# A change to a kernel

A Trainium2 kernel in Tile. Each change is traced through the code before it is run; then its result is given, and at the end why.

## The inputs

From the reference program:

~~~python
D_MODEL = 1024
BATCH = 1
SEQ = 256
DEPTH = 2
DA_HEADS = 4
DA_HEAD_DIM = 64
DA_WIDTH = DA_HEADS * 2 * DA_HEAD_DIM
MLA_HEADS = 4
MLA_Q_RANK = 256
MLA_KV_RANK = 128
MLA_NOPE_DIM = 64
MLA_ROPE_DIM = 32
MLA_V_DIM = 128
ROPE_THETA = 10000.0
AB_IN_WIDTH = 3 * DA_WIDTH + MLA_Q_RANK + MLA_KV_RANK + MLA_ROPE_DIM
AB_MIX_WIDTH = DA_WIDTH + MLA_HEADS * MLA_V_DIM
DIL_HEADS = 16
DIL_HEAD_DIM = 64
DIL_PATTERNS = ((128, 1), (512, 4), (2048, 16))
DIL_Q_BLOCK = 64
Q_BLOCK = 128
MOE_GROUPS = 4
MOE_EXPERTS_PER_GROUP = 8
MOE_EXPERTS = MOE_GROUPS * MOE_EXPERTS_PER_GROUP
MOE_TOP_K = 2
MOE_HIDDEN = 512
MOE_BLOCK = 256
N_EVEN = (DEPTH + 1) // 2
N_ODD = DEPTH // 2
DEEPNORM_ALPHA = (2 * DEPTH) ** 0.25
DEEPNORM_BETA = (8 * DEPTH) ** -0.25
NORM_EPS = 1e-5
kernel_name = 'hybrid_diff_mla_dilated_hmoe_encoder'
_drawn_inputs = setup_inputs
def setup_inputs(seed: int = 0) -> dict:
    key = jax.random.key(seed)
    ks = iter(jax.random.split(key, 32))
    def nrm(shape, scale):
        return jax.random.normal(next(ks), shape, jnp.float32) * scale
    def gain(shape):
        return 1.0 + nrm(shape, 0.02)
    d = D_MODEL
    dil_w = DIL_HEADS * DIL_HEAD_DIM
    return {
        'x': nrm((BATCH, SEQ, d), 1.0),
        'w_in_ab': nrm((N_EVEN, d, AB_IN_WIDTH), d ** -0.5),
        'lam_q1': nrm((N_EVEN, DA_HEAD_DIM), 0.1),
        'lam_k1': nrm((N_EVEN, DA_HEAD_DIM), 0.1),
        'lam_q2': nrm((N_EVEN, DA_HEAD_DIM), 0.1),
        'lam_k2': nrm((N_EVEN, DA_HEAD_DIM), 0.1),
        'diff_norm_g': gain((N_EVEN, 2 * DA_HEAD_DIM)),
        'mla_q_norm_g': gain((N_EVEN, MLA_Q_RANK)),
        'w_uq': nrm((N_EVEN, MLA_Q_RANK, MLA_HEADS * (MLA_NOPE_DIM + MLA_ROPE_DIM)), MLA_Q_RANK ** -0.5),
        'mla_kv_norm_g': gain((N_EVEN, MLA_KV_RANK)),
        'w_ukv': nrm((N_EVEN, MLA_KV_RANK, MLA_HEADS * (MLA_NOPE_DIM + MLA_V_DIM)), MLA_KV_RANK ** -0.5),
        'w_out_ab': nrm((N_EVEN, AB_MIX_WIDTH, d), AB_MIX_WIDTH ** -0.5 * DEEPNORM_BETA),
        'w_in_c': nrm((N_ODD, d, 3 * dil_w), d ** -0.5),
        'w_out_c': nrm((N_ODD, dil_w, d), dil_w ** -0.5 * DEEPNORM_BETA),
        'ln_mix_g': gain((DEPTH, d)),
        'ln_mix_b': nrm((DEPTH, d), 0.02),
        'moe_w_group': nrm((DEPTH, d, MOE_GROUPS), d ** -0.5),
        'moe_b_group': nrm((DEPTH, MOE_GROUPS), 0.01),
        'moe_w_route': nrm((DEPTH, d, MOE_EXPERTS), d ** -0.5),
        'moe_b_route': nrm((DEPTH, MOE_EXPERTS), 0.01),
        'moe_w_gate': nrm((DEPTH, MOE_EXPERTS, d, MOE_HIDDEN), d ** -0.5),
        'moe_w_up': nrm((DEPTH, MOE_EXPERTS, d, MOE_HIDDEN), d ** -0.5),
        'moe_w_down': nrm((DEPTH, MOE_EXPERTS, MOE_HIDDEN, d), MOE_HIDDEN ** -0.5 * DEEPNORM_BETA),
        'ln_ffn_g': gain((DEPTH, d)),
        'ln_ffn_b': nrm((DEPTH, d), 0.02),
    }
def setup_inputs(seed=0):
    import zlib
    import numpy as np
    out = dict(_drawn_inputs(seed))
    spreads = {}
    factors = {'lam_k2': 4.88,
     'diff_norm_g': 24.793,
     'mla_q_norm_g': 8.0,
     'mla_kv_norm_g': 8.0,
     'moe_b_group': 30.519,
     'moe_b_route': 15.868}
    for name, (base, spread) in spreads.items():
        noise = np.random.default_rng([zlib.crc32(name.encode()), seed]).standard_normal(out[name].shape)
        drawn = base * np.exp(spread * noise) if base else spread * noise
        out[name] = __import__('jax').numpy.asarray(drawn.astype(out[name].dtype))
    for name, factor in factors.items():
        out[name] = (out[name] * factor).astype(out[name].dtype)
    return out
~~~

## The kernel

This version passes the check below. Parts that the changes do not touch are left out, as marked.

~~~python
import math
from contextlib import ExitStack
import concourse.bass as bass
import concourse.tile as tile
from concourse import mybir
from concourse._compat import with_exitstack
F32 = mybir.dt.float32
F32R = mybir.dt.float32r
BF16 = mybir.dt.bfloat16
I32 = mybir.dt.int32
AF = mybir.ActivationFunctionType
OP = mybir.AluOpType
AX = mybir.AxisListType
PSUM = bass.MemoryType.PSUM
D = 1024
T = 256
KK = D // 128
HID = 512
GROUPS = 4
PER_GROUP = 8
EXPERTS = GROUPS * PER_GROUP
CAP = 64
SMALL = 32
FIXED = 4
HEAVY = 4
SORTED = EXPERTS - FIXED
BLOCKS = [(2, i) for i in range(0, FIXED + HEAVY, 2)]
BLOCKS += [(4, i) for i in range(FIXED + HEAVY, EXPERTS, 4)]
MAX_EXTRA = (2 * T) // (SMALL + 1)
ALPHA = (2 * 2) ** 0.25
EPS = 1e-5
LAM_INIT = 0.8 - 0.6 * math.exp(-0.3 * 0)
NEG = -1.0e30
RING = 18
PT_BUFS = 3
E_BUFS = 5
WH_BUFS = 3
LOOP_AFTER = len(BLOCKS) - 2
PIECE = 2048
AHEAD = 99
CLOCK = 43
LATE = 1, 11
WO_ORDER = (0, 4, 1, 5, 2, 6, 3, 7), tuple(range(8))
CLOCK_START = 32
CLOCK_NEXT = 60
CLOCK_LAST = 18
DA_SLOPES = [(2.0 ** (-8.0 / 4)) ** (i + 1) for i in range(4)]
DIL_SLOPES = [(2.0 ** (-8.0 / 16)) ** (i + 1) for i in range(16)]
DA_SCALE = 64.0 ** -0.5
MLA_SCALE = 96.0 ** -0.5
DIL_SCALE = 64.0 ** -0.5
C_ID, C_COS, C_IOTA, C_D32, C_LT8, C_END = 0, 128, 384, 448, 480, 544
@with_exitstack
def trunk(ctx, tc, xT_d, x_d, wab_d, wla_d, wuq_d, wukv_d, woab_d, wc_d, wocd, wr_d, rb_d, gate_d, up_d, down_d,
          pv_d, lnrow_d, lam_d, const_d, tri_d, strip_d, out_d):
    nc = tc.nc
    cst = ctx.enter_context(tc.tile_pool(name="cst", bufs=1))
    ring = ctx.enter_context(tc.tile_pool(name="ring", bufs=RING))
    keep = ctx.enter_context(tc.tile_pool(name="keep", bufs=1))
    small = ctx.enter_context(tc.tile_pool(name="small", bufs=2))
    ps = ctx.enter_context(tc.tile_pool(name="ps", bufs=8, space=PSUM))
    def bank(name):
        return ps.tile([128, 512], F32, tag="bank", name=name)
    def piece(src, name):
        t = ring.tile([128, PIECE], F32, tag="w", name=name)
        nc.sync.dma_start(t, src)
        return t
    def piece_parts(parts, name):
        t = ring.tile([128, PIECE], F32, tag="w", name=name)
        for o, src in parts:
            nc.sync.dma_start(t[:, o:o + src.shape[-1]], src)
        return t
    def copy(i, out, in_):
        if i % 2:
            nc.scalar.activation(out, in_, AF.Copy)
        else:
            nc.vector.tensor_copy(out, in_)
    eps = cst.tile([128, 1], F32, name="eps")
    nc.vector.memset(eps, EPS)
    ones_b = cst.tile([128, 128], BF16, name="ones_b")
    nc.vector.memset(ones_b, 1.0)
    zero_b = cst.tile([128, 128], BF16, name="zero_b")
    nc.vector.memset(zero_b, 0.0)
    ones_f = cst.tile([128, 128], F32, name="ones_f")
    nc.vector.memset(ones_f, 1.0)
    nc.scalar.preload_act_table_set("natural_log_exp_and_others")
    def keep_clock(b, n):
        for i in range(n):
            nc.tensor.matmul(b[:, 0:128], lhsT=ones_b, rhs=ones_b, start=True, stop=True)
    keep_clock(bank("clk0"), CLOCK_START)
    xT = ring.tile([128, KK, T], F32, tag="w", name="xT0")
    la_w = [ring.tile([128, PIECE], F32, tag="w", name=f"wla{j}") for j in range(2)]
    for a, n in ((0, 1), (1, 1), (2, 2), (4, 2), (6, 2)):
        nc.sync.dma_start(xT[:, a:a + n], xT_d[:, a:a + n])
        o = a % 4 * 448
        nc.sync.dma_start(la_w[a // 4][:, o:o + n * 448], wla_d[:, a * 448:(a + n) * 448])
    pv = cst.tile([128, pv_d.shape[1]], F32, name="pv")
    nc.sync.dma_start(pv, pv_d)
    con = cst.tile([128, C_END], F32, name="con")
    tri = small.tile([128, 128], F32, name="tri_f", bufs=1)
    rb = cst.tile([128, 2, 36], F32, name="rb")
    wr = cst.tile([128, 2, KK, 36], F32, name="wr")
    xn_res = keep.tile([128, 2, D], F32, tag="x", name="x0")
    def load_late():
        nc.sync.dma_start(tri, tri_d)
        nc.sync.dma_start(rb, rb_d.partition_broadcast(128))
        nc.sync.dma_start(wr, wr_d)
        for c in range(2):
            nc.sync.dma_start(xn_res[:, c], x_d[c])
    ident = con[:, C_ID:C_ID + 128]
    cosin = con[:, C_COS:C_COS + 256]
    iota = con[:, C_IOTA:C_IOTA + CAP]
    desc32 = con[:, C_D32:C_D32 + 32]
    lower8 = con[:, C_LT8:C_LT8 + 64].rearrange("p (a b) -> p a b", a=8)
    tri_b = cst.tile([128, 128], BF16, name="tri_b")
    def rstd_of(out, mean_sq, n):
        nc.scalar.activation(out, mean_sq, AF.Ln, bias=eps)
        nc.scalar.activation(out, out, AF.Exp, scale=-0.5)
    marks = {}
    def bias_strip(b, which):
        with ExitStack() as order:
            if "made" in marks:
                order.enter_context(tc.issue_after(marks["made"].ins))
            marks["strip"] = nc.gpsimd.dma_start(b, strip_d[which])
        return b
    def softmax_rows(pool, score, strip, scale, name):
        e = pool.tile([128, 2, T], F32, tag="e", name="e" + name, bufs=E_BUFS)
        st = pool.tile([128, 4], F32, tag="st", name="st" + name, bufs=8)
# ... lines 129 to 142 left out
    def transposed(pool, p, name, i):
        pt = bank("pt" + name)
        ptv = pt.rearrange("p (k q) -> p k q", k=2)
        for c in range(2):
            for k in range(2):
                nc.tensor.transpose(ptv[:, k, c * 128:(c + 1) * 128], p[:, c, k * 128:(k + 1) * 128], ident)
        s = pool.tile([128, 2, T], F32, tag="pT", name="pT" + name, bufs=PT_BUFS)
        copy(i, s, ptv)
        return s
    def split_into(parts, src, low=nc.vector):
        high = nc.scalar.activation(parts[0], src, AF.Copy)
        marks["split"] = high, low.tensor_tensor(parts[1], src, parts[0].bitcast(F32), op=OP.subtract)
    def split(pool, src, name):
        parts = [pool.tile([128] + list(src.shape[1:]), F32R, tag=t, name=name + t, bufs=WH_BUFS) for t in ("wh", "wl")]
        split_into(parts, src)
        return parts
    def mm3(out, lhs, rhs, first, last):
        nc.tensor.matmul(out, lhsT=lhs[0], rhs=rhs[0], start=first, stop=False)
        nc.tensor.matmul(out, lhsT=lhs[0], rhs=rhs[1], start=False, stop=False)
        nc.tensor.matmul(out, lhsT=lhs[1], rhs=rhs[0], start=False, stop=last)
    class Jobs:
        def __init__(self):
            self.todo, self.made = [], []
        def put(self, prep, run):
            self.todo.append((prep, run))
        def next(self):
            while len(self.made) < 2 and self.todo:
                prep, run = self.todo.pop(0)
                self.made.append((prep(), run))
            made, run = self.made.pop(0)
            run(made)
    class OutProj:
        def __init__(self, pool, o, w_tiles, order):
            self.pool, self.o, self.w, self.order = pool, o, w_tiles, order
            self.acc, self.done = None, [[0, 0], [0, 0]]
        def prep(self, kk):
            i = self.order.index(kk)
            v = self.w[i // 2][:, i % 2 * 1024:i % 2 * 1024 + 1024]
            return [split(self.pool, v[:, h * 512:(h + 1) * 512], f"wo{kk}{h}") for h in range(2)]
        def prep_piece(self, j):
            parts = [keep.tile([128, PIECE], F32R, tag=t, name=f"wo{j}{t}") for t in ("r", "xT")]
            with tc.issue_after(marks["exp"].ins):
                for i in range(4):
                    split_into([p[:, i * 512:(i + 1) * 512] for p in parts], self.w[j][:, i * 512:(i + 1) * 512],
                               nc.gpsimd)
            return {self.order[2 * j + k]: [[p[:, (2 * k + h) * 512:(2 * k + h + 1) * 512] for p in parts] for h in range(2)]
                    for k in range(2)}
        def run(self, kk, w, cs=(0, 1), hs=(0, 1)):
            if self.acc is None:
                self.acc = [[bank(f"mix{c}{h}") for h in range(2)] for c in range(2)]
            for c in cs:
                sl = slice(c * 128, (c + 1) * 128)
                for h in hs:
                    n = self.done[c][h]
                    mm3(self.acc[c][h], [p[:, kk, sl] for p in self.o], w[h], n == 0, n == KK - 1)
                    self.done[c][h] += 1
        def keep_last(self, kks, ws):
            self.last = [(kk, ws[kk]) for kk in kks]
            return self
        def finish(self, c, h):
            for kk, w in self.last:
                self.run(kk, w, (c,), (h,))
            return self.acc[c][h]
    def load_rows(which):
        gb = keep.tile([128, 2, D], F32, tag="gb", name=f"gb{which}")
        for j in range(2):
            nc.gpsimd.dma_start(gb[:, j], lnrow_d[which, j:j + 1, :].partition_broadcast(128))
        return gb
    def moments(stt, c, which):
        mv = small.tile([128, 4], F32, tag="mv", name=f"mv{which}{c}")
        nc.vector.bn_aggr(mv[:, 0:2], stt)
        nc.vector.tensor_scalar(mv[:, 3:4], mv[:, 0:1], -1.0, None, op0=OP.mult)
        rstd_of(mv[:, 2:3], mv[:, 1:2], 1)
        nc.scalar.activation(mv[:, 3:4], mv[:, 3:4], AF.Copy, scale=mv[:, 2:3])
        return mv
    def stats(c, which):
        return small.tile([128, 2, 6], F32, tag="bn", name=f"bn{which}{c}")
    def carried(r, name):
        accs = {}
        for h in range(2):
            for c in range(2):
                accs[c, h] = bank(f"fin{name}{c}{h}")
                nc.tensor.matmul(accs[c, h], lhsT=ident, rhs=r[:, c, h * 512:(h + 1) * 512], start=True, stop=False)
        return accs
    def moments_of(accs, which):
        stt = [stats(c, which) for c in range(2)]
        mv = small.tile([128, 4, 2], F32, tag="mv2", name=f"mv2{which}")
        for h in range(2):
            for c in range(2):
                nc.vector.bn_stats(stt[c][:, h], accs[c, h])
        for c in range(2):
            nc.vector.bn_aggr(mv[:, 0:2, c], stt[c])
        rstd_of(mv[:, 2], mv[:, 1], 1)
        nc.vector.scalar_tensor_tensor(mv[:, 3], mv[:, 0], -1.0, mv[:, 2], op0=OP.mult, op1=OP.mult)
        return [[mv[:, i, c:c + 1] for i in range(4)] for c in range(2)]
    def centred(out, acc, mv):
        nc.scalar.activation(out, acc, AF.Identity, bias=mv[3], scale=mv[2])
    def scaled(out, r, mv):
        for h in range(2):
            sl = slice(h * 512, (h + 1) * 512)
            nc.vector.tensor_scalar(out[:, sl], r[:, sl], mv[:, 0:1], mv[:, 2:3], op0=OP.subtract, op1=OP.mult)
    def gcol(which, kk):
        g0 = 8 + 16 * which + kk
        return pv[:, g0:g0 + 1], pv[:, g0 + 8:g0 + 9]
    def affine_col(i, out, src, which, kk):
        g, bb = gcol(which, kk)
        if i:
            return nc.scalar.activation(out, src, AF.Identity, bias=bb, scale=g)
        return nc.vector.tensor_scalar(out, src, g, bb, op0=OP.mult, op1=OP.add)
    def columns(out, r, c, k4, which):
        b = bank(f"tr{which}{c}{k4}")
        for k in range(4):
            kk = 4 * k4 + k
            nc.tensor.transpose(b[:, k * 128:(k + 1) * 128], r[:, c, kk * 128:(kk + 1) * 128], ident)
        nc.scalar.activation(out, b.rearrange("p (k t) -> p k t", k=4), AF.Copy)
    def affine_rows(x, gb):
        made = [nc.gpsimd.tensor_tensor(x[:, c], x[:, c], gb[:, j], op=op)
                for c in range(2) for j, op in enumerate((OP.mult, OP.add))]
        return made[0], made[2]
    def affine_from(r, x, gb):
        for c in range(2):
            nc.vector.tensor_tensor(r[:, c], x[:, c], gb[:, 0], op=OP.mult)
            nc.vector.tensor_tensor(r[:, c], r[:, c], gb[:, 1], op=OP.add)
    def behind(later, earlier):
        tc.add_manual_dep(later.ins, earlier.ins.name,
                          mybir.DependencyInfo(mybir.DependencyClass.Sync, mybir.DependencyReason.DATA), reason="behind")
    wrb = cst.tile([128, KK, 36], F32, name="wrb")
    wsum = cst.tile([128, 72], F32, name="wsum")
# ... lines 271 to 285 left out
    def mixer_norm(pool, op, x_in, r, layer):
        which = 2 * layer
        clk = bank(f"clk{layer}")
        keep_clock(clk, 1)
        lg_ps = []
        rT = [pool.tile([128, KK, 128], F32, tag=f"y{c}", name=f"rT{layer}{c}", bufs=1) for c in range(2)]
        stt = [stats(c, which) for c in range(2)]
        mvs = []
        def residual(c, h):
            sl = slice(h * 512, (h + 1) * 512)
            nc.vector.scalar_tensor_tensor(r[:, c, sl], x_in[:, c, sl], ALPHA, op.finish(c, h),
                                           op0=OP.mult, op1=OP.add)
            marks["res"] = nc.vector.bn_stats(stt[c][:, h], r[:, c, sl])
        def turned(c, k4):
            columns(rT[c][:, 4 * k4:4 * k4 + 4], r, c, k4, which)
        def logits(c, k4):
            if k4 == 0:
                lg_ps.append(bank(f"lg{layer}{c}"))
            for kk in range(4 * k4, 4 * k4 + 4):
                last = nc.tensor.matmul(lg_ps[c][:, 0:36], lhsT=rT[c][:, kk], rhs=wr[:, layer, kk],
                                        start=kk == 0, stop=kk == KK - 1)
            return last
        residual(0, 0)
        residual(0, 1)
        mvs.append(moments(stt[0], 0, which))
        turned(0, 0)
        turned(0, 1)
        residual(1, 0)
        turned(1, 0)
        residual(1, 1)
        logits(0, 0)
        turned(1, 1)
        logits(0, 1)
        mvs.append(moments(stt[1], 1, which))
        logits(1, 0)
        return lg_ps, mvs, logits(1, 1), clk
    def normalised(out, r, mvs):
        for c in range(2):
            for h in range(2):
                sl = slice(h * 512, (h + 1) * 512)
                centred(out[:, c, sl], r[:, c, sl], [mvs[c][:, i:i + 1] for i in range(4)])
    def route(pool, lg_ps, mvs, layer):
        v = nc.vector
        def t(shape, name, dt=F32):
            return pool.tile([128] + shape, dt, tag="rt_" + name, name=f"{name}{layer}", bufs=1)
        lg, gsel, f8, r8 = t([2, 36], "lg"), t([2, 4], "gsel"), t([2, 8], "f8"), t([2, 8], "r8")
        key, cmax, gd = t([2, 32], "key"), t([2], "cmax"), t([2], "gd")
        M = t([2, 32], "M", BF16)
        rk = [bank(f"rk{layer}{c}") for c in range(2)]
        def groups(a):
            return a.rearrange("p (g e) -> p g e", g=4)
        def spread(a):
            return a[:, None, :].to_broadcast([128, 4, 8])
        def chosen(c):
            return gsel[:, c, :, None].to_broadcast([128, 4, 8])
# ... lines 341 to 370 left out
        def weights_of():
# ... lines 372 to 375 left out
            v.tensor_reduce(pg, cs, axis=AX.X, op=OP.add)
            oh = t([2, 2, 32], "oh")
            for j in range(2):
                for c in range(2):
                    v.scalar_tensor_tensor(groups(oh[:, j, c]), spread(r8[:, c]), float(j), chosen(c),
                                           op0=OP.is_equal, op1=OP.mult)
            fo = t([2, 2, 32], "fo")
            v.tensor_tensor(fo, oh, lg[:, None, :, 4:36].to_broadcast([128, 2, 2, 32]), op=OP.mult)
            w = t([2, 2], "w")
            v.tensor_reduce(w, fo, axis=AX.X, op=OP.add)
# ... lines 386 to 390 left out
            v.tensor_tensor(w[:, 1], w[:, 1], w[:, 0], op=OP.mult)
            v.tensor_tensor(oh, oh, w[:, :, :, None].to_broadcast([128, 2, 2, 32]), op=OP.mult)
            v.tensor_tensor(oh[:, 0], oh[:, 0], oh[:, 1], op=OP.add)
            return oh[:, 0]
        def ordered(W):
            n, sh = SORTED, [128, SORTED, SORTED]
# ... lines 397 to 399 left out
            big = pool.tile([128, n, n], F32, tag="y0", name=f"big{layer}", bufs=1)
# ... lines 401 to 403 left out
            one = pool.tile([128, n, n], F32, tag="y1", name=f"one{layer}", bufs=1)
# ... lines 405 to 418 left out
            v.memset(lite[:, 0:FIXED], 0.0)
            v.tensor_scalar(lite[:, FIXED:], place, float(HEAVY), float(CAP - SMALL), op0=OP.is_gt, op1=OP.mult)
            extra = t([32], "extra")
            v.tensor_tensor(cnt, rk[0][:, 64:96], lite, op=OP.add)
            v.tensor_scalar(extra, cnt, float(CAP), None, op0=OP.is_gt)
            for j in range(2, T // CAP + 1):
                v.scalar_tensor_tensor(extra, cnt, float(CAP * j), extra, op0=OP.is_gt, op1=OP.add)
            n_f = t([1], "n_f")
            v.tensor_reduce(n_f, extra, axis=AX.X, op=OP.add)
            n_i = t([1], "n_i", I32)
            marks["ordered"] = v.tensor_copy(n_i, n_f)
            return ids, out, extra, lite, n_i
        return key, weights_of, ordered
    def select(pool, keys, ne, cap, name, step=2):
        sel = pool.tile([128, 2, ne, cap], F32, tag="sel", name="sel" + name)
        for c in range(0, 2, step):
            sh = [128, step, ne, cap]
            marks["sel"] = nc.vector.tensor_tensor(sel[:, c:c + step], iota[:, None, None, 0:cap].to_broadcast(sh),
                                    keys[:, c:c + step, :, None].to_broadcast(sh), op=OP.is_equal)
        return sel.rearrange("p c e s -> p c (e s)")
    def slot_side(pool, sel, ws, ne, cap, name):
        n = ne * cap
        b = bank("slot" + name)
        for c in range(2):
            nc.tensor.matmul(b[0:n, 0:ne], lhsT=sel[:, c], rhs=ws[:, c], start=c == 0, stop=c == 1)
        for c in range(2):
            nc.tensor.transpose(b[0:n, 128 * (c + 1):128 * (c + 2)], sel[:, c], ident)
        wcol = pool.tile([128, 1], F32, tag="wcol", name="wcol" + name)
        for s in range(ne):
            nc.vector.tensor_copy(wcol[cap * s:cap * s + cap], b[cap * s:cap * s + cap, s:s + 1])
        selT = pool.tile([128, 256], F32R, tag="selT", name="selT" + name)
        nc.scalar.activation(selT[0:n], b[0:n, 128:384], AF.Copy)
        return wcol, selT, b
    def gather(xg, x, which, sel, o, n, name, evict=lambda kk: 1, first=False, todo=range(KK)):
        per = 512 // n
        for k0 in range(todo[0], todo[-1] + 1, 8 if first else per):
            bs = [bank("xg" + name) for _ in range(2 if first else 1)]
            kks = range(k0, k0 + per * len(bs))
            out = {kk: bs[(kk - k0) // per][:, kk % per * n:(kk % per + 1) * n] for kk in kks}
            for b in bs if first else ():
                nc.tensor.matmul(b, lhsT=zero_b, rhs=ones_b[:, None, :].to_broadcast([128, 4, 128]), start=True, stop=False)
            for kk, c in [(kk, c) for c in range(2) for kk in kks] if first else [(kk, c) for kk in kks for c in range(2)]:
                nc.tensor.matmul(out[kk], lhsT=x[:, c, kk * 128:(kk + 1) * 128], rhs=sel[:, c, o:o + n],
                                 start=not first and c == 0, stop=c == 1 and (not first or kk % per == per - 1))
            for kk in kks:
                done = affine_col(evict(kk), xg[:, kk, o:o + n], out[kk], which, kk)
                if evict(kk) == 0:
                    marks["evict"] = done
    def hidden(pool, g_ps, u_ps, n, name):
        h = pool.tile([128, HID], F32, tag="h", name="h" + name, bufs=1)
        marks["silu"] = nc.scalar.activation(h[0:n], g_ps[0:n], AF.Silu)
        nc.vector.tensor_tensor(h[0:n], h[0:n], u_ps[0:n], op=OP.mult)
        hT = pool.tile([128, 4, 128], F32, tag="hT", name="hT" + name)
        b = bank("hT" + name)
        bv = b.rearrange("p (k s) -> p k s", k=4)
        for k in range(4):
            turn = nc.tensor.transpose(bv[:, k, 0:n], h[0:n, k * 128:(k + 1) * 128], ident[0:n, 0:n])
        marks["hT"] = nc.vector.tensor_copy(hT[:, :, 0:n], bv[:, :, 0:n])
        return hT, turn
    def combine(pool, y_ps, side, n, r, name, first=False, accs=None):
        wcol, selT, _ = side
        yh = pool.tile([128, 2, 512], F32R, tag="y0", name="yh" + name, bufs=1)
        yl = pool.tile([128, 2, 512], F32R, tag="y1", name="yl" + name, bufs=1)
        for h in range(2):
            last = nc.scalar.activation(yh[0:n, h], y_ps[h][0:n], AF.Copy, scale=wcol[0:n])
            nc.vector.scalar_tensor_tensor(yl[0:n, h], y_ps[h][0:n], wcol[0:n], yh[0:n, h].bitcast(F32),
                                           op0=OP.mult, op1=OP.subtract)
        for h in range(2):
            for c in range(2):
                b = accs[c, h] if accs else bank("cb" + name)
                for j, y in enumerate((yh, yl)):
                    last_mm = nc.tensor.matmul(b, lhsT=selT[0:n, c * 128:(c + 1) * 128], rhs=y[0:n, h],
                                     start=j == 0 and not accs, stop=j == 1)
                if accs:
                    marks["fin"] = last_mm
                    continue
                o = r[:, c, h * 512:(h + 1) * 512]
                if first:
                    nc.vector.scalar_tensor_tensor(o, o, ALPHA, b, op0=OP.mult, op1=OP.add)
                else:
                    nc.vector.tensor_tensor(o, b, o, op=OP.add)
        return last
    moe_w = [{}, {}]
    def load_block(ws, layer, p, upto=99, ids=None):
        w = ws.setdefault(p, {})
        ne, first = BLOCKS[p]
        which = ws.setdefault(("at", p), {})
        for i in range(6 * ne):
            j, o, e = i // (2 * ne), i // ne % 2, i % ne
            if (j, e, o) in w or i >= upto:
                continue
            if e not in which:
                at = first + e - FIXED
                which[e] = first + e if at < 0 else nc.sync.value_load(ids[0:1, at:at + 1], min_val=0, max_val=EXPERTS - 1)
            src = (gate_d, up_d, down_d)[j][layer]
            at, cols = which[e], slice(o * PIECE, (o + 1) * PIECE)
            src = src[at, :, cols] if isinstance(at, int) else src[bass.ds(at, 1), :, cols].rearrange("o p n -> (o p) n")
            name = f"w{j}_{layer}_{p}_{e}_{o}"
            if (p, i) == (len(BLOCKS) - 1, 6 * ne - 1):
                w[j, e, o] = piece_parts([(k * 1024, src[:, k * 1024:(k + 1) * 1024]) for k in range(2)], name)
            else:
                w[j, e, o] = piece(src, name)
    def expert_block(pool, layer, p, ws, xg, side, r, fetch, rows):
        name = f"_{layer}_{p}"
        ne = BLOCKS[p][0]
        cap = 128 // ne
        o = 128 * (p % 2)
        gu = [bank("g" + name), bank("u" + name)]
        for j in range(2):
            for kk in range(KK):
                for s in range(ne):
                    up = nc.tensor.matmul(gu[j][cap * s:cap * s + cap], lhsT=xg[:, kk, o + cap * s:o + cap * s + cap],
                                     rhs=ws[j, s, kk // 4][:, kk % 4 * 512:kk % 4 * 512 + 512],
                                     start=kk == 0, stop=kk == KK - 1)
            if j == 0:
                accs = carried(r, name) if p + 1 == len(BLOCKS) else None
        side = side()
        hT, turn = hidden(pool, gu[0], gu[1], 128, name)
        if p == 0:
            with tc.issue_after(marks["hT"].ins):
                rows()
            fetch(range(0, 4))
# ... lines 541 to 543 left out
        y_ps = [bank("y0" + name), bank("y1" + name)]
        for k2 in range(2):
            for h in range(2):
                for k in (2 * k2, 2 * k2 + 1):
                    for s in range(ne):
                        w0 = k % 2 * 1024 + h * 512
                        nc.tensor.matmul(y_ps[h][cap * s:cap * s + cap], lhsT=hT[:, k, cap * s:cap * s + cap],
                                         rhs=ws[2, s, k // 2][:, w0:w0 + 512], start=k == 0, stop=k == 3)
        if p == 0:
            fetch(range(4, KK))
        return combine(pool, y_ps, side, 128, r, name, p == 0, accs), accs
    def extra_block(pool, layer, x, key, W, extra, lite, r):
        name = f"_x{layer}"
        v = nc.vector
        oh = pool.tile([128, 32], F32, tag="x_oh", name="x_oh")
        v.tensor_scalar(oh, extra, 0.0, None, op0=OP.is_gt)
        v.tensor_tensor(oh, oh, desc32, op=OP.mult)
        dm = pool.tile([128, 2], F32, tag="x_dm", name="x_dm")
        v.tensor_reduce(dm[:, 0:1], oh, axis=AX.X, op=OP.max)
        v.tensor_scalar(oh, oh, dm[:, 0:1], None, op0=OP.is_equal)
        eid = pool.tile([128, 1], I32, tag="x_eid", name="x_eid")
        v.tensor_scalar(eid, dm[:, 0:1], -1.0, float(EXPERTS), op0=OP.mult, op1=OP.add)
        ohb = oh[:, None, :].to_broadcast([128, 2, 32])
        pr = pool.tile([128, 2, 2, 32], F32, tag="x_pr", name="x_pr")
        v.tensor_tensor(pr[:, 0], key, ohb, op=OP.mult)
        v.tensor_tensor(pr[:, 1], W, ohb, op=OP.mult)
        col = pool.tile([128, 2, 2, 1], F32, tag="x_col", name="x_col")
        v.tensor_reduce(col, pr, axis=AX.X, op=OP.add)
        rem = pool.tile([128, 32], F32, tag="x_rem", name="x_rem")
        v.tensor_tensor(rem, extra, oh, op=OP.mult)
        v.tensor_reduce(dm[:, 1:2], rem, axis=AX.X, op=OP.add)
        v.tensor_tensor(rem, lite, oh, op=OP.mult)
        v.tensor_reduce(dm[:, 0:1], rem, axis=AX.X, op=OP.add)
        v.scalar_tensor_tensor(dm[:, 1:2], dm[:, 1:2], -float(CAP), dm[:, 0:1], op0=OP.mult, op1=OP.add)
        v.tensor_scalar(col[:, 0], col[:, 0], dm[:, 1:2], None, op0=OP.add)
        v.tensor_tensor(extra, extra, oh, op=OP.subtract)
        e = nc.gpsimd.value_load(eid[0:1, 0:1], min_val=0, max_val=EXPERTS - 1)
        sel = select(pool, col[:, 0], 1, CAP, name)
        side = slot_side(pool, sel, col[:, 1], 1, CAP, name)
        xg = pool.tile([128, KK, CAP], F32, tag="x_xg", name="x_xg", bufs=1)
        gather(xg, x, 2 * layer, sel, 0, CAP, name)
        def piece(src, q):
            w = pool.tile([128, 1024], F32, tag=f"y{q % 2}", name="x_w", bufs=1)
            nc.gpsimd.dma_start(w, src[layer, bass.ds(e, 1), :, q * 1024:(q + 1) * 1024].rearrange("o p n -> (o p) n"))
            return w
        gu = [bank("g" + name), bank("u" + name)]
        for j, src in enumerate((gate_d, up_d)):
            for q in range(4):
                w = piece(src, q)
                for k in range(2):
                    kk = 2 * q + k
                    nc.tensor.matmul(gu[j][0:CAP], lhsT=xg[:, kk, 0:CAP], rhs=w[:, k * 512:(k + 1) * 512],
                                     start=kk == 0, stop=kk == KK - 1)
        hT, _ = hidden(pool, gu[0], gu[1], CAP, name)
        y_ps = [bank("y0" + name), bank("y1" + name)]
        for k in range(4):
            w = piece(down_d, k)
            for h in range(2):
                nc.tensor.matmul(y_ps[h][0:CAP], lhsT=hT[:, k, 0:CAP], rhs=w[:, h * 512:(h + 1) * 512],
                                 start=k == 0, stop=k == 3)
        combine(pool, y_ps, side, CAP, r, name)
    def moe(layer, acc, x_in, xn, after):
        with tc.tile_pool(name=f"moe{layer}", bufs=2) as pool:
            lead = pool.tile([128, PIECE], F32, name=f"lead{layer}", bufs=1)
            xs = keep.tile([128, 2, D], F32, tag="xT", name=f"xs{layer}")
            ws = moe_w[layer]
            load_block(ws, layer, 0)
            load_block(ws, layer, 1, RING - 12)
            block, i = LATE
            e = BLOCKS[block][1] + i % 2
            nc.sync.dma_start(lead, down_d[layer][e, :, PIECE:2 * PIECE])
            ws[block][2, i % 2, 1] = lead
            lg_ps, mvs, last_lg, clk = mixer_norm(pool, acc, x_in, xn, layer)
            key, weights_of, ordered = route(pool, lg_ps, mvs, layer)
            normalised(xs, xn, mvs)
            gb = load_rows(2 * layer)
            r = xn
            W = ids = None
            for q in range(len(BLOCKS) // 2):
                name = f"_{layer}_q{q}"
                ne, first = BLOCKS[2 * q]
                cap = 128 // ne
                if first < FIXED:
                    keys = key[:, :, first:first + 2 * ne]
                else:
                    keys = keyS[:, :, first - FIXED:first - FIXED + 2 * ne]
                sel = select(pool, keys, 2 * ne, cap, name, 1 if q == 0 else 2)
                xg = keep.tile([128, KK, 4 * CAP], F32, tag=("r", "gb")[q % 2], name="xg" + name)
                gather(xg, xs, 2 * layer, sel, 0, 2 * CAP if q == 0 else 4 * CAP, name,
                       (lambda kk: kk % 2 or kk > 3) if q == 0 else (lambda kk: kk // 2 % 2), q == 0)
                if q == 0:
                    with tc.issue_after(marks["sel"].ins):
                        W = weights_of()
                    with tc.issue_after(marks["evict"].ins):
                        ids, (keyS, WS), extra, lite, n_i = ordered(W)
                def fetch(todo):
                    gather(xg, xs, 2 * layer, sel, 2 * CAP, 2 * CAP, name, todo=todo)
                for p in (2 * q, 2 * q + 1):
                    if p + 1 < len(BLOCKS):
                        load_block(ws, layer, p + 1, AHEAD if p == LOOP_AFTER else 99, ids)
                    o = 128 * (p % 2)
                    at = BLOCKS[p][1]
                    def side():
                        w = W[:, :, at:at + ne] if at < FIXED else WS[:, :, at - FIXED:at - FIXED + ne]
                        return slot_side(pool, sel[:, :, o:o + 128], w, ne, cap, f"_{layer}_{p}")
                    last, accs = expert_block(pool, layer, p, ws.pop(p), xg, side, r, fetch, lambda: affine_from(r, xs, gb))
                    if p == LOOP_AFTER:
                        n = nc.values_load(n_i[0:1, 0:1], min_val=0, max_val=MAX_EXTRA)
                        with tc.If(n > 0):
                            with tc.For_i(0, n):
                                extra_block(pool, layer, xs, key, W, extra, lite, r)
                        load_block(ws, layer, p + 1, 99, ids)
                if q == 0:
                    with tc.issue_after(last_lg.ins):
                        keep_clock(clk, CLOCK)
            nxt = after()
            with tc.issue_after(marks["silu"].ins):
                nc.scalar.preload_act_table_set("natural_log_exp_and_others")
        return nxt, r, accs
    def out_columns(name):
        t = [ring.tile([128, PIECE], F32R, tag="w", name=f"{name}{j}").rearrange("p (k t) -> p k t", k=KK)
             for j in range(2)]
        def put(kk, src):
            nc.scalar.activation(t[0][:, kk], src, AF.Copy)
            return nc.vector.tensor_tensor(t[1][:, kk], src, t[0][:, kk].bitcast(F32), op=OP.subtract)
        return t, put
    def qk_job(pool, jobs, x, w, keep_, key, j, scale, name, made=None):
        v = made or w.rearrange("p (k n) -> p k n", k=KK)[:, :, 128 * j:128 * j + 128]
        def prep():
            if made:
                return [[p[:, 8 * j + 4 * i:8 * j + 4 * i + 4] for p in made] for i in range(2)]
            return [split(pool, v[:, 4 * i:4 * i + 4], f"{name}h{i}") for i in range(2)]
        def run(ws):
            if j == 0:
                keep_[key] = pool.tile([128, 2, T], F32, tag="qk", name=name, bufs=2)
            b = bank(name)
            for kk in range(KK):
                mm3(b[:, 0:T], [p[:, kk % 4] for p in ws[kk // 4]], [p[:, kk] for p in x], kk == 0, kk == KK - 1)
            if j:
                with tc.issue_after(marks["hold"][-1].ins):
                    nc.vector.tensor_copy(keep_[key][:, 1], b[:, 0:T])
            else:
                nc.scalar.activation(keep_[key][:, 0], b[:, 0:T], AF.Copy, scale=scale)
        jobs.put(prep, run)
    def v_job(pool, jobs, x, w, i, out, banks, name):
        v = w.rearrange("p (k n) -> p k n", k=4)
        def prep():
            with ExitStack() as order:
                for m in marks.get("hold", ()) if i < 2 else ():
                    order.enter_context(tc.issue_after(m.ins))
                return [split(pool, v[:, k], f"{name}h{i}{k}") for k in range(2 * (i % 2), 2 * (i % 2) + 2)]
        def run(ws):
            if i == 0:
                banks.extend(bank(f"{name}{c}") for c in range(2))
            for c in range(2):
                for k in range(2):
                    kk = 2 * i + k
                    mm3(banks[c], [p[:, kk, c * 128:(c + 1) * 128] for p in x], ws[k], kk == 0, kk == KK - 1)
            if i == 3:
                for c in range(2):
                    copy(c, out[:, c], banks[c])
        jobs.put(prep, run)
    def heads_ab(pool, xT):
        lam = cst.tile([128, 2], F32, name="lam")
        lamv = pool.tile([128, 256], F32, tag="e", name="lamv", bufs=E_BUFS)
        nlam = cst.tile([128, 1], F32, name="nlam")
        dg = pool.tile([128, 1], F32, name="dg")
        nc.vector.tensor_scalar(dg, pv[:, 0:1], 1.0 - LAM_INIT, None, op0=OP.mult)
        o_parts, put_out = out_columns("oT")
        vab = keep.tile([128, 2, 2, 512], F32, tag="gb", name="vab")
        qkm = keep.tile([128, 2, 4, T], F32, tag="r", name="qkm")
        xh = ring.tile([128, KK, T], F32R, tag="w", name="xh0")
        xl = keep.tile([128, KK, T], F32R, tag="xT", name="xl0")
# ... lines 717 to 736 left out
        lw = piece_parts(((0, wuq_d), (1024, wukv_d)), "lw")
        nc.sync.dma_start(con, const_d)
        nc.sync.dma_start(lamv, lam_d.partition_broadcast(128))
        mla = ring.tile([128, PIECE], F32, tag="w", name="mla")
        jobs = Jobs()
        qks, vbanks = {}, []
        va, vb = vab[:, 0], vab[:, 1]
        def qk_jobs(h):
            w = qk_w[0] if h == 0 else piece(wab_d[h], f"wqk{h}")
            for j in range(2):
                qk_job(pool, jobs, x, w, qks, h, j, DA_SCALE, f"qk{h}{j}")
# ... lines 748 to 775 left out
        def apply(pT, va, h, name):
            b = bank(name)
            for k in range(2):
                nc.tensor.matmul(b[:, 0:T], lhsT=va[:, k, h * 128:(h + 1) * 128], rhs=pT[:, k],
                                 start=k == 0, stop=k == 1)
            return b
        pts, pvs, rss = {}, {}, {}
        def diff_pv(va, h):
            pvs[h] = apply(pts[h], va, h, f"o{h}")
            sq = pool.tile([128, T], F32, tag="sq", name=f"osq{h}", bufs=2)
            nc.scalar.activation(sq, pvs[h][:, 0:T], AF.Square, scale=128.0 ** -0.5)
            rss[h] = sq
        def diff_norm(h):
            b = bank(f"oms{h}")
            nc.tensor.matmul(b[:, 0:T], lhsT=ones_f, rhs=rss[h], start=True, stop=True)
            rs = pool.tile([128, T], F32, tag="rs", name=f"ors{h}", bufs=2)
            rstd_of(rs, b[:, 0:T], T)
            nc.vector.scalar_tensor_tensor(rs, pvs[h][:, 0:T], dg, rs, op0=OP.mult, op1=OP.mult)
            return put_out(h, rs)
# ... lines 795 to 797 left out
        QM, KM = qkm[:, 0], qkm[:, 1]
        def rope(out, b, name):
            tm = ropes
            nc.vector.tensor_tensor(tm[64:96, 0], b[64:96, 0:T], cosin[64:96], op=OP.mult)
            nc.vector.tensor_tensor(tm[64:96, 1], b[96:128, 0:T], cosin[96:128], op=OP.mult)
            nc.vector.tensor_tensor(out, tm[64:96, 0], tm[64:96, 1], op=OP.add)
        def rms_cols(srcs, out, gains, name):
            b = bank(name)
            for j, s in enumerate(srcs):
                sq = pool.tile([128, T], F32, tag="sq", name=f"{name}sq{j}", bufs=2)
                nc.scalar.activation(sq, s[:, 0:T], AF.Square, scale=(128.0 * len(srcs)) ** -0.5)
                nc.tensor.matmul(b[:, 0:T], lhsT=ones_f, rhs=sq, start=j == 0, stop=j == len(srcs) - 1)
            rs = pool.tile([128, T], F32, tag="rs", name=name + "rs", bufs=2)
            rstd_of(rs, b[:, 0:T], T)
            for j, s in enumerate(srcs):
                last = nc.vector.scalar_tensor_tensor(out[j], s[:, 0:T], pv[:, gains + j:gains + j + 1], rs,
                                                      op0=OP.mult, op1=OP.mult)
            marks["rms"] = last,
# ... lines 816 to 838 left out
        def mla_scores(h):
            b = bank(f"scm{h}")
            for c in range(2):
                nc.tensor.matmul(b[:, c * T:(c + 1) * T], lhsT=QM[0:96, h, c * 128:(c + 1) * 128], rhs=KM[0:96, h],
                                 start=True, stop=True)
            e, st = softmax_rows(pool, b, None, MLA_SCALE, f"m{h}")
            nc.vector.reciprocal(st[:, 2:4], st[:, 2:4])
            for c in range(2):
                nc.vector.tensor_scalar(e[:, c], e[:, c], st[:, 2 + c:3 + c], None, op0=OP.mult)
            return e
        def mla_pv(h):
            b = apply(pts["m", h], vb, h, f"om{h}")
            return put_out(4 + h, b[:, 0:T])
# ... lines 852 to 857 left out
        def t_diff(h):
            pts[h] = transposed(pool, ed[h], f"d{h}", h)
        def t_mla(h):
            pts["m", h] = transposed(pool, em[h], f"m{h}", h)
        op = OutProj(pool, o_parts, wo, WO_ORDER[0])
        def out_job(kk):
            jobs.put(lambda: op.prep(kk), lambda w: op.run(kk, w))
# ... lines 865 to 906 left out
        load_block(moe_w[0], 0, 0)
        ws = op.prep_piece(3)
        diff_pv(va, 3)
        mla_pv(2)
# ... lines 911 to 915 left out
        jobs.next()
        return op.keep_last([7, 3], ws)
    def heads_c(pool, x, ws, res, gb):
        qk_w, v_w, wo, made = ws
        o_parts, put_out = out_columns("oTc")
        va = keep.tile([128, 2, D], F32, tag="gb", name="vc")
        jobs, qks = Jobs(), {}
        vbanks = [[], []]
        def qk_jobs(p):
            for j in range(2):
                qk_job(pool, jobs, x, qk_w[p], qks, p, j, DIL_SCALE, f"qkc{p}{j}",
                       None if p else made)
        def v_jobs(h):
            for i in range(4):
                v_job(pool, jobs, x, v_w[2 * h + i // 2], i, va[:, :, h * 512:(h + 1) * 512], vbanks[h], f"vc{h}")
# ... lines 931 to 938 left out
        def out_job(kk):
            jobs.put(lambda: op.prep(kk), lambda w: op.run(kk, w))
        for kk in range(6):
            out_job(kk)
        def scores(p):
# ... lines 944 to 951 left out
            for s in range(2):
                hd = 2 * p + s
                strip = pool.tile([128, 384], F32, tag="strip", name=f"stripc{hd}", bufs=2)
# ... lines 955 to 962 left out
        def transposes(p):
            pts[p] = [transposed(pool, es[p][s], f"c{p}{s}", s) for s in range(2)]
        def attend(p):
            b = bank(f"oc{p}")
            for k in range(2):
                for s in range(2):
                    nc.tensor.matmul(b[64 * s:64 * s + 64, 0:T], lhsT=va[:, k, 128 * p + 64 * s:128 * p + 64 * s + 64],
                                     rhs=pts[p][s][:, k], start=k == 0, stop=k == 1)
            return put_out(p, b[:, 0:T])
# ... lines 972 to 996 left out
        load_block(moe_w[1], 1, 0)
        ws = op.prep_piece(3)
        transposes(7)
        jobs.next()
# ... lines 1001 to 1003 left out
        jobs.next()
        return op.keep_last([6, 7], ws)
    with tc.tile_pool(name="mix0", bufs=1) as pool:
        acc = heads_ab(pool, xT)
    def load_c():
        qk, v = {}, []
        qk[0] = piece(wc_d[0], "wqkc0")
        made = [ring.tile([128, 2 * KK, 128], F32R, tag="w", name=f"wqkc0{n}") for n in "hl"]
# ... lines 1012 to 1023 left out
        return qk, v, [piece(wocd[j], f"woc{j}") for j in range(4)], made
    ws, x, accs = moe(0, acc, xn_res, xn_res, load_c)
    with tc.tile_pool(name="mix1", bufs=1) as pool:
        xl = keep.tile([128, KK, T], F32R, tag="xT", name="xl1")
        xh = keep.tile([128, KK, T], F32R, tag="r", name="xh1")
# ... lines 1029 to 1031 left out
        for h in range(2):
# ... lines 1033 to 1035 left out
            for k2 in (2 * h, 2 * h + 1):
                b = bank(f"tr1{k2}")
                t = pool.tile([128, 2, T], F32, tag="e", name=f"xt1{k2}", bufs=E_BUFS)
# ... lines 1039 to 1047 left out
        marks["hold"] = marks["split"]
        acc = heads_c(pool, (xh, xl), ws, x, load_rows(1))
    _, r, accs = moe(1, acc, x, x, lambda: None)
    gb = load_rows(3)
    mvs = moments_of(accs, 3)
    for h in range(2):
        sl = slice(h * 512, (h + 1) * 512)
        for c in range(2):
# ... lines 1056 to 1060 left out
            else:
                nc.vector.scalar_tensor_tensor(o, accs[c, h], mv[0], gb[:, 0, sl], op0=OP.subtract, op1=OP.mult)
                nc.vector.scalar_tensor_tensor(o, o, mv[2], gb[:, 1, sl], op0=OP.mult, op1=OP.add)
            (nc.sync, nc.scalar)[c].dma_start(out_d[c, :, sl], o)
def _shape_constants(np):
    con = np.zeros((128, C_END), np.float32)
# ... lines 1067 to 1079 left out
    con[96:128, C_COS:C_COS + 256] = np.concatenate([-sin, sin])
    con[:, C_IOTA:C_IOTA + CAP] = np.arange(1, CAP + 1)
    con[:, C_D32:C_D32 + 32] = np.arange(32, 0, -1)
    con[:, C_LT8:C_LT8 + 64] = np.tril(np.ones((8, 8), np.float32), -1).reshape(1, -1)
# ... lines 1084 to 1087 left out
    def rows(w, parts):
        k = w.shape[0] // 128
        w = w.reshape(k, 128, w.shape[1])
        return np.concatenate([w[:, :, a:b] for a, b in parts], 2).transpose(1, 0, 2).reshape(128, -1)
# ... lines 1092 to 1105 left out
    def pieces(w, order):
        return w.reshape(8, 128, D)[list(order)].reshape(4, 2, 128, D).transpose(0, 2, 1, 3).reshape(4, 128, 2048)
# ... lines 1108 to 1131 left out
def kernel(**inputs):
# ... lines 1133 to 1138 left out
    for k, a in named.items():
        arrays[f"in_{k}_dram"] = a
        args.append(nc.dram_tensor(f"in_{k}_dram", a.shape, mybir.dt.from_np(a.dtype), kind="ExternalInput").ap())
    args.append(nc.dram_tensor("out_0_dram", (2, 128, D), F32, kind="ExternalOutput").ap())
# ... lines 1143 to 1147 left out
~~~

## The check

Each version is built for the chip and then run in the instruction-level simulator with its race detector on. The run must end, and the outputs must be finite and agree with the reference within bounds. A version can fail by a data race, a semaphore race, a deadlock, NaN or inf, wrong values, a read of memory that it has not written, or a refusal by the build. The simulator fills memory that was never written with NaN and refuses most reads of bytes that still belong to an earlier tile. Tile gives a tile its slot at its first write; tiles of one tag take their slots in the order in which the code first writes them, while other ready work may be reordered; a deadlock over slots is found when the kernel is built.

## Change 1, to the kernel above

~~~diff
--- before.py
+++ after.py
@@ -39,7 +39,7 @@
 PIECE = 2048
 AHEAD = 99
 CLOCK = 43
-LATE = 1, 11
+LATE = 10, 11
 WO_ORDER = (0, 4, 1, 5, 2, 6, 3, 7), tuple(range(8))
 CLOCK_START = 32
 CLOCK_NEXT = 60
@@ -430,7 +430,7 @@
             return ids, out, extra, lite, n_i
         return key, weights_of, ordered
     def select(pool, keys, ne, cap, name, step=2):
-        sel = pool.tile([128, 2, ne, cap], F32, tag="sel", name="sel" + name)
+        sel = pool.tile([128, 2, ne, cap], F32, tag="sel", name="sel" + name, bufs=1)
         for c in range(0, 2, step):
             sh = [128, step, ne, cap]
             marks["sel"] = nc.vector.tensor_tensor(sel[:, c:c + step], iota[:, None, None, 0:cap].to_broadcast(sh),
@@ -446,7 +446,7 @@
         wcol = pool.tile([128, 1], F32, tag="wcol", name="wcol" + name)
         for s in range(ne):
             nc.vector.tensor_copy(wcol[cap * s:cap * s + cap], b[cap * s:cap * s + cap, s:s + 1])
-        selT = pool.tile([128, 256], F32R, tag="selT", name="selT" + name)
+        selT = pool.tile([128, 256], F32R, tag="selT", name="selT" + name, bufs=1)
         nc.scalar.activation(selT[0:n], b[0:n, 128:384], AF.Copy)
         return wcol, selT, b
     def gather(xg, x, which, sel, o, n, name, evict=lambda kk: 1, first=False, todo=range(KK)):
@@ -468,7 +468,7 @@
         h = pool.tile([128, HID], F32, tag="h", name="h" + name, bufs=1)
         marks["silu"] = nc.scalar.activation(h[0:n], g_ps[0:n], AF.Silu)
         nc.vector.tensor_tensor(h[0:n], h[0:n], u_ps[0:n], op=OP.mult)
-        hT = pool.tile([128, 4, 128], F32, tag="hT", name="hT" + name)
+        hT = pool.tile([128, 4, 128], F32, tag="hT", name="hT" + name, bufs=1)
         b = bank("hT" + name)
         bv = b.rearrange("p (k s) -> p k s", k=4)
         for k in range(4):
@@ -580,7 +580,7 @@
         e = nc.gpsimd.value_load(eid[0:1, 0:1], min_val=0, max_val=EXPERTS - 1)
         sel = select(pool, col[:, 0], 1, CAP, name)
         side = slot_side(pool, sel, col[:, 1], 1, CAP, name)
-        xg = pool.tile([128, KK, CAP], F32, tag="x_xg", name="x_xg", bufs=1)
+        xg = pool.tile([128, KK, CAP], F32, tag="hT", name="x_xg", bufs=1)
         gather(xg, x, 2 * layer, sel, 0, CAP, name)
         def piece(src, q):
             w = pool.tile([128, 1024], F32, tag=f"y{q % 2}", name="x_w", bufs=1)
@@ -604,15 +604,14 @@
         combine(pool, y_ps, side, CAP, r, name)
     def moe(layer, acc, x_in, xn, after):
         with tc.tile_pool(name=f"moe{layer}", bufs=2) as pool:
-            lead = pool.tile([128, PIECE], F32, name=f"lead{layer}", bufs=1)
+            leads = [pool.tile([128, PIECE], F32, name=f"lead{layer}{i}", bufs=1) for i in range(2)]
             xs = keep.tile([128, 2, D], F32, tag="xT", name=f"xs{layer}")
             ws = moe_w[layer]
             load_block(ws, layer, 0)
             load_block(ws, layer, 1, RING - 12)
-            block, i = LATE
-            e = BLOCKS[block][1] + i % 2
-            nc.sync.dma_start(lead, down_d[layer][e, :, PIECE:2 * PIECE])
-            ws[block][2, i % 2, 1] = lead
+            for lead, i in zip(leads, LATE):
+                nc.sync.dma_start(lead, down_d[layer][BLOCKS[1][1] + i % 2, :, PIECE:2 * PIECE])
+                ws[1][2, i % 2, 1] = lead
             lg_ps, mvs, last_lg, clk = mixer_norm(pool, acc, x_in, xn, layer)
             key, weights_of, ordered = route(pool, lg_ps, mvs, layer)
             normalised(xs, xn, mvs)
~~~

### Trace

1. The diff, hunk by hunk.
 - `LATE` goes from `1, 11` to `10, 11`: two indices of block 1 instead of a (block, index) pair.
 - `select`: tag `sel` in the moe pool gets `bufs=1` (the pool default is 2).
 - `slot_side`: tag `selT` gets `bufs=1`.
 - `hidden`: tag `hT` gets `bufs=1`.
 - `extra_block`: `x_xg` moves from its own tag to tag `hT`, `bufs=1`.
 - `moe`: one `lead` tile of 8 KiB per partition becomes two, filled by two `nc.sync` DMAs and stored under `ws[1][2, i % 2, 1]`.

2. `LATE` and the loads. `BLOCKS` has four entries with ne=2 (first 0, 2, 4, 6) and six with ne=4 (8 to 28), so ten blocks, and `LOOP_AFTER` is 8. In `load_block` with ne=2, i=10 gives j=2, o=1, e=0, and i=11 gives j=2, o=1, e=1. The new loop writes keys (2,0,1) and (2,1,1). The source is `down_d[layer][2 + i % 2, :, 2048:4096]`, which equals `cols` for o=1 and experts 2 and 3. The first `load_block(ws, layer, 1, RING - 12)` loads i=0..5, so neither key is taken. At p=0 the second call loads i=6..9 and skips 10 and 11 through `(j, e, o) in w`. Block 1 then reads `ws[2, s, 1]` from a lead tile for both s. Indices and contents agree. The unpacking `block, i = LATE` is gone, and its names have no other printed use in `moe`.

3. Do the two leads get separate memory? They carry distinct names, `lead00` and `lead01`, but no tag, inside a list. Whether the default tag follows the name or the assignment variable is not shown for a comprehension. If it follows the names, each has its own slot. If it made them share one slot, the second DMA would wait for block 1's down matmuls. This is left open and the verdict need not rest on it.

4. Space. Added: 8192 bytes per partition. Removed: one `sel` slot (2·8·32·4 = 2048), one `selT` slot (1024), one `hT` slot (2048) and `x_xg` (8·64·4 = 2048), together 7168. Net growth is 1024 bytes. `route` and several tile lists are partly left out, so the total cannot be formed; the growth is small.

5. `hT` with `x_xg`. Both are 512 fp32 per partition. In `extra_block` the gather writes `x_xg`, the gate and up matmuls read it, then `hidden` first writes `hT`. Does anything read `x_xg` after that write? The down matmuls take `lhsT=hT[:, k, 0:CAP]` and `combine` takes `side`, so no. The previous holder, block 8's `hT`, is last read by block 8's down matmuls, earlier in the code. The sharing has no cycle. With ordinary blocks, `hT` of p is last read before `hT` of p+1 is written.

6. `selT` with one slot. `slot_side` of block p writes it and `combine` of p reads it, both inside `expert_block(p)`. The next writer is `slot_side` of p+1, or of the extra block after p=8. In the extra block, `combine(pool, y_ps, side, CAP, r, name)` is its last reader, before block 9's `selT`. The lifetimes do not overlap.

7. `sel` with one slot, first trips. q=0: `select` writes `sel_0_q0`; readers are the gather, `fetch` during p=0 (`sel` columns from 128), and `slot_side` at p=0 and p=1. q=1: `select` comes after `expert_block(1)` in the code, so every reader of the q0 tile precedes the q1 write. The same holds at q=2 and q=3.

8. `sel` on the last trip, q=4. `select` writes `sel_0_q4`, covering blocks 8 and 9. `expert_block(8)` reads columns 0:128 through `side()`. Then, because `p == LOOP_AFTER`, `extra_block` is traced inside `tc.If(n > 0)` and `tc.For_i(0, n)`. It calls `sel = select(pool, col[:, 0], 1, CAP, name)`, a new tile of tag `sel`. Is `sel_0_q4` finished by then? No: p=9 follows the loop, and its `side()` does `slot_side(pool, sel[:, :, o:o + 128], w, ne, cap, ...)` with o=128 on the q4 tile. Those matmuls and transposes are accessors of `sel_0_q4`. With two slots the extra tile took the other one; with one slot it must wait for the q4 tile's release.

9. Could block 9's reads run early and release the slot? They write `b = bank("slot" + name)`, a tile of PSUM tag `bank`. Tiles of one tag are first written in code order, so block 9's slot bank follows the extra block's `slot_x0` bank. The first write of that bank is `nc.tensor.matmul(b[0:n, 0:ne], lhsT=sel[:, c], ...)`, which reads the extra `sel`. The cycle is: extra `sel` waits for release of `sel_0_q4`; that release waits for block 9's `slot_side`; that one's bank waits for the extra block's bank; and that bank's matmul waits for the extra `sel`. The loop body is also a unit that lies before block 9. Free PSUM banks, eight in all, do not help, since the order of first writes is what binds.

10. Does a run with n = 0 avoid it? The slot is assigned while the kernel is built, and the body is traced whatever n holds at run time. The cycle is found for layer 0 at build. The left-out lines of `expert_block` (541 to 543) cannot remove it, because the printed `side = side()` for p=9 stands after the loop.

11. Weighing. The late loads, `selT`, `hT` and `x_xg` trace clean. The uncertain points are the 1 KiB of growth, which could only be an earlier refusal, and the default tag of the two leads. The one-slot `sel` is certain on every schedule: a tile still needed by block 9 holds the only slot that the extra block's selection needs. The forecast is a deadlock over slots when the kernel is built.

Verdict before the run: it deadlocks (chance of passing: 4 in 100).

### Result

The version deadlocked.

~~~text
DeadlockException: Deadlock detected!
Tile w2_0_9_2_0_3203 (needed by I-3204, InstDMACopy from kernel.py::66) is waiting for a slot of tag 'w' of pool 'ring' (bufs=18); all of that tag's slots are held by w0_0_9_0_0_3140, w0_0_9_0_1_3175, w0_0_9_1_0_3151, w0_0_9_1_1_3177, w0_0_9_2_0_3162, w0_0_9_2_1_3179, w0_0_9_3_0_3173, w0_0_9_3_1_3181, w1_0_9_0_0_3183, w1_0_9_0_1_3191, w1_0_9_1_0_3185, w1_0_9_1_1_3193, w1_0_9_2_0_3187, w1_0_9_2_1_3195, w1_0_9_3_0_3189, w1_0_9_3_1_3197, w2_0_9_0_0_3199, w2_0_9_1_0_3201.
Tile sel_x0_3417 (needed by I-3374, BassTileConditionalBlock from kernel.py::651) is waiting for a slot of tag 'sel' of pool 'moe0' (bufs=1); all of that tag's slots are held by sel_0_q4_3100.
If the tiles on a line above must be live at the same time, raise bufs= for their tag or give some of them another tag.
  line 1142, in kernel: with tile.TileContext(nc) as tc:
~~~

## Trying a fix

Steps 8 and 9 found it: `sel_x0_3417` needs the one `sel` slot that `sel_0_q4_3100` holds for block 9. The `ring` line follows: 8+8+2 of block 9's 24 pieces fill 18 slots. Tag `y0`, free from block 8's `combine` until `piece`, can hold the extra selection.

~~~diff
--- before.py
+++ after.py
@@ -430,6 +430,6 @@
             return ids, out, extra, lite, n_i
         return key, weights_of, ordered
-    def select(pool, keys, ne, cap, name, step=2):
-        sel = pool.tile([128, 2, ne, cap], F32, tag="sel", name="sel" + name, bufs=1)
+    def select(pool, keys, ne, cap, name, step=2, tag="sel"):
+        sel = pool.tile([128, 2, ne, cap], F32, tag=tag, name="sel" + name, bufs=1)
         for c in range(0, 2, step):
             sh = [128, step, ne, cap]
@@ -579,5 +579,5 @@
         v.tensor_tensor(extra, extra, oh, op=OP.subtract)
         e = nc.gpsimd.value_load(eid[0:1, 0:1], min_val=0, max_val=EXPERTS - 1)
-        sel = select(pool, col[:, 0], 1, CAP, name)
+        sel = select(pool, col[:, 0], 1, CAP, name, tag="y0")
         side = slot_side(pool, sel, col[:, 1], 1, CAP, name)
         xg = pool.tile([128, KK, CAP], F32, tag="hT", name="x_xg", bufs=1)
~~~

The extra `sel` takes 512 bytes of the existing `y0` slot. Its readers, `slot_side` and `gather`, stand before the first `piece` writes `y0`, and `yh` of block 8 is already read. No wait then points forward to block 9. Nothing is added to the change's net 1024 bytes per partition, but left-out tiles hide the space total. A refusal over space is the main risk, judged small. Chance of passing: 88 in 100.

The patched version passed the check.

The pass confirms that no cycle of slot waits is left when the extra selection sits in `y0`, and that the space suffices; it was not run on a chip. The patch cures the fault for the check and keeps every hunk of the change. It gives up an overlap: the first `piece`, which also writes `y0`, now waits for the readers of the extra `sel`. The share of each hunk was not tested alone.

## Why change 1 failed

Tiles that are live together need separate slots; the rule comes from the check's text on slots and from the message's own advice. Before the change, the pool's `bufs=2` gave the extra selection a second slot while block 9's half of the q=4 tile was still to be read. The edge that holds block 9 behind the conditional is not in the message; the order of first writes in tag `bank` is its likely source.

On a chip. The build stops while the instructions are being ordered, so no program exists and nothing reaches a chip.

The trace in hindsight. The forecast was reached for its stated reason. Step 8 decided it. Step 9 closed the cycle through the `bank` order, which the message does not show, so that edge stays likely. The trace did not foresee the line about the ring, which is likely a consequence.

Steps 3 and 4 left doubts, which the patched version settles. It keeps both leads and passes. It adds no slot to the change's net growth of 1024 bytes per partition and still builds, so that growth was no obstacle. The `selT`, `hT` and `x_xg` sharing of steps 5 and 6 is kept and passes, and so does the single `sel` slot for the ordinary blocks.

To carry over. When a tag's `bufs` is cut, list every caller that makes a tile of that tag, those inside a conditional or loop included, and check whether as many older tiles of the tag as it has slots are still read in code after that call.
